# A change to a kernel

A Trainium2 kernel in Tile. Each change is traced through the code before it is run; then its result is given, and at the end why.

## The inputs

From the reference program:

~~~python
D_MODEL = 2048
BATCH = 1
SEQ = 256
DEPTH = 2
N_A_LAYERS = DEPTH // 2
N_B_LAYERS = DEPTH - N_A_LAYERS
EPS = 1e-6
GLA_HEADS = 4
GLA_KEY_DIM = D_MODEL // 2
GLA_VAL_DIM = D_MODEL
GLA_HEAD_K = GLA_KEY_DIM // GLA_HEADS
GLA_HEAD_V = GLA_VAL_DIM // GLA_HEADS
GLA_GATE_RANK = 16
GLA_GATE_NORMALIZER = 16.0
GLA_CHUNK = 64
MOBA_HEADS = 16
MOBA_HEAD_DIM = D_MODEL // MOBA_HEADS
MOBA_BLOCK = 256
MOBA_TOPK = 3
MOBA_Q_CHUNK = 32
REL_BUCKETS = 32
REL_MAX_DISTANCE = 128
FFN_HIDDEN = ((8 * D_MODEL // 3 + 255) // 256) * 256
CONV_WIDTH = 3
kernel_name = "yoco_gla_moba_convffn_t5bias"
_drawn_inputs = setup_inputs
def setup_inputs(seed: int = 0) -> dict:
    key = jax.random.key(seed)
    ks = jax.random.split(key, 21)
    f32 = jnp.float32
    def nrm(k, shape, scale):
        return jax.random.normal(k, shape, f32) * scale
    def gain(k, shape):
        return 1.0 + 0.02 * jax.random.normal(k, shape, f32)
    D, KD, VD, R = D_MODEL, GLA_KEY_DIM, GLA_VAL_DIM, GLA_GATE_RANK
    HD = MOBA_HEADS * MOBA_HEAD_DIM
    F = FFN_HIDDEN
    return {
        "x": nrm(ks[0], (BATCH, SEQ, D), 1.0),
        "gla_norm": gain(ks[1], (N_A_LAYERS, D)),
        "gla_w_in": nrm(ks[2], (N_A_LAYERS, D, 2 * KD + 2 * VD), D ** -0.5),
        "gla_gk_w1": nrm(ks[3], (N_A_LAYERS, D, R), D ** -0.5),
        "gla_gk_w2": nrm(ks[4], (N_A_LAYERS, R, KD), R ** -0.5),
        "gla_gk_b": nrm(ks[5], (N_A_LAYERS, KD), 0.1),
        "gla_o_norm": gain(ks[6], (N_A_LAYERS, GLA_HEAD_V)),
        "gla_w_out": nrm(ks[7], (N_A_LAYERS, VD, D), VD ** -0.5),
        "kv_norm": gain(ks[8], (D,)),
        "kv_w": nrm(ks[9], (D, 2 * HD), D ** -0.5),
        "k_norm_w": gain(ks[10], (MOBA_HEAD_DIM,)),
        "moba_norm": gain(ks[11], (N_B_LAYERS, D)),
        "moba_w_q": nrm(ks[12], (N_B_LAYERS, D, HD), D ** -0.5),
        "moba_q_norm": gain(ks[13], (N_B_LAYERS, MOBA_HEAD_DIM)),
        "moba_w_out": nrm(ks[14], (N_B_LAYERS, HD, D), HD ** -0.5),
        "rel_bias": nrm(ks[15], (REL_BUCKETS, MOBA_HEADS), 0.2),
        "ffn_norm": gain(ks[16], (DEPTH, D)),
        "ffn_w_up": nrm(ks[17], (DEPTH, D, 2 * F), D ** -0.5),
        "ffn_conv_w": nrm(ks[18], (DEPTH, CONV_WIDTH, 2 * F), CONV_WIDTH ** -0.5),
        "ffn_conv_b": nrm(ks[19], (DEPTH, 2 * F), 0.02),
        "ffn_w_down": nrm(ks[20], (DEPTH, F, D), F ** -0.5),
    }
def setup_inputs(seed=0):
    import zlib
    import numpy as np
    out = dict(_drawn_inputs(seed))
    spreads = {}
    factors = {'gla_o_norm': 4.389,
     'kv_norm': 8.0,
     'k_norm_w': 8.0,
     'moba_norm': 8.0,
     'moba_q_norm': 8.0,
     'ffn_norm': 3.051,
     'ffn_conv_b': 3.02,
     'rel_bias': 3.101}
    for name, (base, spread) in spreads.items():
        noise = np.random.default_rng([zlib.crc32(name.encode()), seed]).standard_normal(out[name].shape)
        drawn = base * np.exp(spread * noise) if base else spread * noise
        out[name] = __import__('jax').numpy.asarray(drawn.astype(out[name].dtype))
    for name, factor in factors.items():
        out[name] = (out[name] * factor).astype(out[name].dtype)
    return out
~~~

## The kernel

This version passes the check below.

~~~python
import math
from contextlib import ExitStack, nullcontext
import concourse.bass as bass
import concourse.tile as tile
from concourse import mybir
from concourse._compat import with_exitstack
F32 = mybir.dt.float32
F32R = mybir.dt.float32r
I32 = mybir.dt.int32
AF = mybir.ActivationFunctionType
OP = mybir.AluOpType
AX = mybir.AxisListType
PSUM = bass.MemoryType.PSUM
DRAM = bass.MemoryType.DRAM
D = 2048
S = 256
KT = D // 128
NP = KT // 2
KD = 1024
VD = 2048
GH = 4
HV = VD // GH
MH = 16
F = 5632
FT = F // 128
EPS = 1e-6
NEG = -3.0e38
C_GN, C_KVN, C_MN, C_FN, C_ON, C_KN, C_QN, C_CW = 0, 16, 32, 48, 80, 84, 85, 86
C_CB = C_CW + 2 * 3 * 2 * FT
NC_COLS = C_CB + 2 * 2 * FT
def _order(text):
    return [(int(k.rstrip("+^")), k[len(k.rstrip("+^")):]) for k in text.split()]
EARLY = (1, 3, 5, 7)
ASIDE = (9, 11, 13, 15, 16)
MADE = (9, 11, 13, 17, 15, 16, 19, 12, 14, 10)
FIRST = "0 1+ 2 3^ 4 5+ 7^ 6 9+ 11^ 8 13+ 15^ 10 16+ 17^ 14 19+ 18 12^ 20 21"
ORDERS = [[_order(FIRST), _order("0 2 4 6 1+ 3^ 8 5+ 7^ 10 9+ 11^ 14 13+ 15^ 16+ 18 17^ 19+ 12^ 20 21")],
          [_order(FIRST), _order("0 1+ 3^ 2 5+ 7^ 4 9+ 11^ 6 13+ 15^ 8 16+ 17^ 18 19+ 12^ 14^ 10^ 20 21")]]
def _tail(order):
    return min(3, len(order) - 1 - max(i for i, (_, seven) in enumerate(order) if seven))
class WeightStream:
    AHEAD = 2
    def __init__(self, tc, raw, parts):
        self.tc, self.nc, self.raw, self.parts = tc, tc.nc, raw, parts
        self.chunks, self.halves = [], []
        self.tiles, self.split = {}, {}
        self.n_dma = self.n_split = 0
        self.cuts, self.lead = {}, {}
        self.loads, self.holds, self.between = [], {}, {}
        self.quads, self.slot, self.high = set(), None, None
    def _chunk(self, rows, a, b, *halves, deep=True, slots=False):
        self.halves += [(len(self.chunks), *half, deep) for half in halves]
        self.chunks.append((rows, a, b, slots, len(self.halves) - 1))
    @staticmethod
    def rows(w, g, c0, n=2048):
        return w[g, 128 * c0:128 * (c0 + n)].rearrange("(p c) -> p c", p=128)
    def add(self, w, g, cols, deep):
        for c0 in range(0, cols, 2048):
            n = min(2048, cols - c0)
            self._chunk(self.rows(w, g, c0, n), 0, n, *((o, 1024) for o in range(0, n, 1024)), deep=deep)
    def add_quads(self, w, g, order, parked):
        for i, (_, seven) in enumerate(order):
            rows = self.rows(w, g, 2048 * i)
            self.quads |= {len(self.chunks), len(self.chunks) + bool(seven)}
            if seven:
                self._chunk(rows, 512, 2048, (0, 512), (512, 1024))
                self._chunk(parked[g, i], 0, 2048, (0, 1024), (1024, 1024), slots=seven == "^")
            else:
                self._chunk(rows, 0, 2048, (0, 1024), (1024, 1024))
    def start(self, engine, dst, src):
        d = engine.dma_start(dst, src)
        n = len(self.loads)
        self.loads.append(d.ins)
        if n in self.holds:
            self.tc.add_manual_dep(d.ins, self.loads[self.holds[n]].name,
                                   mybir.DependencyInfo(mybir.DependencyClass.Sync, mybir.DependencyReason.DATA))
        return d
    def queue(self):
        return self.tc.issue_after(self.high.ins) if self.high and self.n_split < 20 else nullcontext()
    def _dma(self, upto):
        while self.n_dma < min(upto, len(self.chunks)):
            rows, a0, b0, slots, _ = self.chunks[self.n_dma]
            if slots:
                t = [self.slot([128, 1024], F32, "sums") for _ in range(2)]
                for i in range(2):
                    self.nc.sync.dma_start(t[i], rows[:, 1024 * i:1024 * i + 1024])
            else:
                t = self.raw.tile([128, 2048], F32, name="wraw")
                for a, b in self.cuts.get(self.n_dma, ((0, b0 - a0),)):
                    self.start(self.nc.sync, t[:, a:b], rows[:, a0 + a:a0 + b])
                    for job in self.lead.get((self.n_dma, a), ()):
                        job()
            self.tiles[self.n_dma] = t
            self.n_dma += 1
    def prefetch(self, i):
        nc = self.nc
        while self.n_split < len(self.halves):
            n = self.n_split
            c, o, width, deep = self.halves[n]
            if n > i + self.AHEAD + deep:
                break
            self._dma(c + 1)
            t = self.tiles[c]
            src = t[o // 1024] if isinstance(t, list) else t[:, o:o + width]
            if deep and n % 4 == 3:
                hi, lo = self.slot([128, 1024], F32R, "whi"), self.slot([128, 1024], F32R, "wlo")
            else:
                hi = self.parts.tile([128, 1024], F32R, name="whi")
                lo = self.parts.tile([128, 1024], F32R, name="wlo")
            for a, b in ((0, 512), (512, 1024)) if n < 4 else ((0, src.shape[1]),):
                with self.queue():
                    self.high = nc.scalar.copy(hi[:, a:b], src[:, a:b])
                for job in self.between.get((n, a), ()):
                    job()
                self.low = nc.vector.tensor_sub(lo[:, a:b], src[:, a:b], hi[:, a:b].bitcast(F32))
            self.split[n] = (hi, lo)
            self.n_split += 1
            if self.chunks[c][-1] == n:
                del self.tiles[c]
                self._dma(c + (6 if c in self.quads else 4))
    def get(self, i, less=0):
        self.prefetch(i - less)
        return self.split.pop(i)
@with_exitstack
def trunk(ctx: ExitStack, tc: tile.TileContext, xT, cst, msk, w1p, w2a, w_k, w_qa, w_v2, w_v, w_g, w_go,
          w_up0, w_dn0, w_kk, w_kv, w_mq, w_mo, w_up1, w_dn1, rel, onehot, out):
    nc = tc.nc
    V, A, T = nc.vector, nc.scalar, nc.tensor
    keep = ctx.enter_context(tc.tile_pool(name="keep", bufs=1))
    big = ctx.enter_context(tc.tile_pool(name="big", bufs=36))
    raw = ctx.enter_context(tc.tile_pool(name="raw", bufs=4))
    parts = ctx.enter_context(tc.tile_pool(name="parts", bufs=3))
    tmp = ctx.enter_context(tc.tile_pool(name="tmp", bufs=6))
    small = ctx.enter_context(tc.tile_pool(name="small", bufs=2))
    acc_ps = ctx.enter_context(tc.tile_pool(name="acc_ps", bufs=3, space=PSUM))
    mis_ps = ctx.enter_context(tc.tile_pool(name="mis_ps", bufs=2, space=PSUM))
    dram = ctx.enter_context(tc.tile_pool(name="dram", bufs=1, space=DRAM))
    def slot(shape, dt, name):
        return big.tile(shape, dt, name=name, tag="slot")
    def temp(name, shape=(128, 2, S), dt=F32):
        return tmp.tile(list(shape), dt, name=name, tag="temp")
    def bank(name, shape):
        return mis_ps.tile(list(shape), F32, name=name, tag="bank")
    ws = WeightStream(tc, raw, parts)
    ahead = [[(g, i) for g, order in enumerate(orders) for i, (_, seven) in enumerate(order) if seven]
             for orders in ORDERS]
    parked = []
    for layer, todo in enumerate(ahead):
        t = dram.tile([len(todo), 128, 2048], F32, name=f"tsum{layer}")
        parked.append({at: t[n] for n, at in enumerate(todo)})
    plan = [(w_v2, 1, 16384), (w_v, 2, 8192), (w_k, 4, 4096), (w_qa, 4, 4096), (w_g, 8, 4096), (w_go, 8, 4096),
            (w_up0, FT, 4096), (w_dn0, 2, None),
            (w_mq, 4, 8192), (w_kk, 4, 8192), (w_kv, 4, 8192), (w_mo, 8, 4096),
            (w_up1, FT, 4096), (w_dn1, 2, None)]
    for w, groups, cols in plan:
        for g in range(groups):
            if cols:
                ws.add(w, g, cols, w in (w_k, w_qa, w_g, w_go, w_up0, w_mo, w_up1))
            else:
                layer = int(w is w_dn1)
                ws.add_quads(w, g, ORDERS[layer][g], parked[layer])
    ws.slot = slot
    hs = [slot([128, 2, 2, S], F32, f"h{p}") for p in range(NP // 2)]
    h = [hs[p // 2][:, p % 2] for p in range(NP)]
    cs = keep.tile([128, NC_COLS], F32, name="cs")
    mk = keep.tile([128, 256], F32, name="mk")
    ones = keep.tile([128, 128], F32R, name="ones")
    one = keep.tile([128, 1], F32, name="one")
    kqw = keep.tile([128, 1], F32, name="kqw")
    mhalf = keep.tile([128, 8], F32, name="mhalf")
    V.memset(ones.bitcast(F32), 1.0)
    idle = slot([128, 512], F32R, "idle")
    nc.gpsimd.memset(idle.bitcast(F32), 0.0)
    junk = bank("junk", (128, 512))
    for _ in range(7):
        T.matmul(junk, ones, idle, start=True, stop=True)
    V.memset(one, 1.0)
    gn = keep.tile([128, KT], F32, name="gn")
    A.dma_start(gn, cst[:, C_GN:C_GN + KT])
    A.preload_act_table_set("natural_log_exp_and_others")
    V.memset(mhalf, -0.5)
    def load_x(p):
        for i in range(2) if p == 0 else (slice(0, 2),):
            ws.start(nc.sync if p else A, h[p][:, i], xT[p].rearrange("a (b c) -> a b c", b=2)[:, i])
    ws.cuts = {0: ((0, 512), (512, 1024), (1024, 1536), (1536, 2048)), 1: ((0, 1024), (1024, 2048)),
               2: ((0, 1024), (1024, 2048))}
    ws.holds = {4: 0, 5: 2, 6: 3, 7: 4, 8: 5, 9: 6, 10: 7, 11: 8, 12: 9, 13: 10, 14: 11, 21: 18, 22: 18, 23: 18, 24: 18}
    for p, at in ((0, (0, 0)), (1, (0, 1024)), (2, (1, 0)), (3, (1, 1024)), (4, (2, 1024)), (5, (3, 0)), (6, (4, 0)),
                  (7, (5, 0))):
        ws.lead.setdefault(at, []).append(lambda p=p: load_x(p))
    w1f = slot([128, KT, 16], F32, "w1f")
    w2s = slot([17, KD], F32, "w2s")
    def load_rest():
        ws.start(nc.sync, w1f.rearrange("a b c -> a (b c)"), w1p)
        ws.start(nc.sync, w2s, w2a)
        ws.start(nc.sync, cs, cst)
        ws.start(nc.sync, mk, msk)
    ws.lead[6, 0] = [load_rest]
    ws._dma(3)
    ident = mk[:, 0:128]
    tri = mk[:, 128:256].bitcast(I32)
    def col(c):
        return gn[:, c - C_GN:c - C_GN + 1] if C_GN <= c < C_GN + KT else cs[:, c:c + 1]
    def make_xw(p, c, name):
        x = slot([128, 2, 2 * S], F32R, name)
        for i in range(2):
            n = col(c + 2 * p + i)
            if p == i == 0 and c == C_GN:
                V.tensor_scalar(x[:, i, :S], h[p][:, i, :], n, None, op0=OP.mult)
            elif c == C_GN:
                with ws.queue():
                    ws.high = A.activation(x[:, i, :S], h[p][:, i, :], AF.Copy, scale=n)
            else:
                A.activation(x[:, i, :S], h[p][:, i, :], AF.Copy, scale=n)
            V.scalar_tensor_tensor(x[:, i, S:], h[p][:, i, :], n, x[:, i, :S].bitcast(F32),
                                   op0=OP.mult, op1=OP.subtract)
        return x
    def add_squares(p, acc):
        if p == 0:
            with ws.queue():
                A.activation(acc, h[p], AF.Square)
        else:
            sq = temp("hsq")
            with ws.queue():
                A.activation(sq, h[p], AF.Square)
            V.tensor_add(acc, acc, sq)
    def rsqrt(dst, src, scale, shape):
        m = temp("rs_m", shape)
        V.tensor_scalar(m, src, scale, EPS, op0=OP.mult, op1=OP.add)
        y = temp("rs_y", shape)
        A.activation(y, m, AF.Ln)
        A.activation(y, y, AF.Exp, scale=-0.5)
        u = temp("rs_u", shape)
        A.activation(u, y, AF.Square)
        V.tensor_mul(u, u, m)
        V.tensor_scalar(u, u, -0.5, 1.5, op0=OP.mult, op1=OP.add)
        V.tensor_mul(dst, y, u)
    def spread_sum(ps, sq):
        halves_ = temp("sum_parts", dt=F32R)
        split(halves_[:, 0], halves_[:, 1], sq)
        for i in range(2):
            T.matmul(ps, ones, halves_[:, i], start=i == 0, stop=i == 1)
    def token_rstd(acc, columns):
        ps = bank("sum_h", (128, S + 2))
        V.tensor_add(acc[:, 0], acc[:, 0], acc[:, 1])
        spread_sum(ps[:, :S], acc[:, 0])
        n = S + 2 if columns else S
        if columns:
            sum_columns(ps[:, S:], acc)
        r = small.tile([128, S + 2], F32, name="rstd_h")
        rsqrt(r[:, :n], ps[:, :n], 1.0 / D, (128, n))
        return r[:, :S], r[:, S:]
    def sum_columns(ps, acc):
        for t in range(2):
            T.matmul(ps[:, t:t + 1], acc[:, 0, 128 * t:128 * t + 128], one, start=True, stop=True)
    def column_rstd(acc):
        ps = bank("sum_h", (128, 2))
        V.tensor_add(acc[:, 0], acc[:, 0], acc[:, 1])
        sum_columns(ps, acc)
        m, r = (small.tile([128, 2], F32, name=n) for n in ("mean_h", "col_h"))
        V.tensor_scalar(m, ps, 1.0 / D, EPS, op0=OP.mult, op1=OP.add)
        nc.gpsimd.tensor_tensor(r, m, mhalf[:, :2], op=OP.pow)
        return r
    cur = [0]
    later = []
    def after(steps, job):
        later.append((cur[0] + steps, job))
    def make_ahead(layer, w, first, every):
        def work(at):
            t = raw.tile([128, 2048], F32, name="wraw")
            b12, b11, b22, b21 = (t[:, 512 * i:512 * i + 512] for i in range(4))
            jobs = [lambda: V.tensor_sub(b22, b22, b12), lambda: V.tensor_sub(b12, b12, b11),
                    lambda: V.tensor_add(b11, b22, b11), lambda: V.tensor_sub(b21, b21, b11)]
            nc.sync.dma_start(t, ws.rows(w, at[0], 2048 * at[1]))
            for i, job in enumerate(jobs):
                after(4 + i, job)
            after(8, lambda: nc.gpsimd.dma_start(parked[layer][at], t))
        for i, at in enumerate(ahead[layer]):
            after(first + every * i, lambda at=at: work(at))
    def step(less=0):
        due = [job for at, job in later if at <= cur[0]]
        later[:] = [(at, job) for at, job in later if at > cur[0]]
        for job in due:
            job()
        halves_ = ws.get(cur[0], less)
        cur[0] += 1
        return halves_
    def gemm(xs, kts):
        ps = acc_ps.tile([128, 2, 512], F32, name="acc")
        for q0 in range(0, kts, 8):
            two = [step(), step(1)]
            tiles_ = [(q0 + 4 * i + k, b, i, k * 256 + b * 128) for i in range(2) for k in range(4) for b in range(2)]
            for kt, b, i, c in tiles_:
                T.matmul(ps[:, b, :], two[i][0][:, c:c + 128], xs(kt), start=kt == 0, stop=False)
            for kt, b, i, c in tiles_:
                T.matmul(ps[:, b, :S], two[i][1][:, c:c + 128], xs(kt)[:, :S], start=False, stop=kt == kts - 1)
        ws.prefetch(cur[0])
        return ps
    def gemm_tok(xs, groups=1):
        out_ = [acc_ps.tile([128, 2, 512], F32, name="acc") for _ in range(groups)]
        for q0 in range(0, KT, 2):
            for ps in out_:
                hi, lo = step()
                for ks in ((0,), (1,)) if cur[0] < 5 and groups > 1 else ((0, 1),):
                    tiles_ = [(q0 + k, t, k * 512) for k in ks for t in range(2)]
                    for x0 in (0, S):
                        for kt, t, c in tiles_:
                            T.matmul(ps[:, t, :], xs(kt)[:, x0 + 128 * t:x0 + 128 * t + 128], hi[:, c:c + 512],
                                     start=kt == 0 and x0 == 0, stop=False)
                    for kt, t, c in tiles_:
                        T.matmul(ps[:, t, :], xs(kt)[:, 128 * t:128 * t + 128], lo[:, c:c + 512],
                                 start=False, stop=kt == KT - 1)
        ws.prefetch(cur[0])
        return out_ if groups > 1 else out_[0]
    def rows(xs):
        return lambda kt: xs[kt // 2][:, kt % 2, :]
    def both(ps, name):
        t = temp(name)
        A.copy(t, ps[:, :, S:])
        V.tensor_add(t, t, ps[:, :, :S])
        return t
    def bc(r):
        return r[:, None, :S].to_broadcast([128, 2, S])
    def residual(ps, p):
        V.tensor_add(h[p], h[p], ps[:, :, S:])
        V.tensor_add(h[p], h[p], ps[:, :, :S])
    def split(dst_hi, dst_lo, src):
        A.copy(dst_hi, src)
        V.tensor_sub(dst_lo, src, dst_hi.bitcast(F32))
    class Norm:
        def __init__(self, c, name, rows=True, columns=False):
            self.c, self.name, self.rows, self.columns, self.xs = c, name, rows, columns, []
            self.acc = keep.tile([128, 2, S], F32, name="acc_sq", tag="acc_sq")
        def operand(self, p):
            self.xs.append(make_xw(p, self.c, self.name))
        def feed(self, p):
            self.operand(p)
            add_squares(p, self.acc)
        def close(self):
            if self.rows:
                self.rstd, self.col = token_rstd(self.acc, self.columns)
            else:
                self.col = column_rstd(self.acc)
    make_ahead(0, w_dn0, 24, 11)
    nrm = Norm(C_GN, "xw", columns=True)
    ws.between = {(0, 0): [lambda: nrm.operand(0)], (1, 512): [lambda: nrm.operand(1)]}
    ws.prefetch(0)
    for p in range(2, NP):
        after(2 * p - 3, lambda p=p: nrm.operand(p))
    for p in range(NP):
        after(8 + p, lambda p=p: add_squares(p, nrm.acc))
    after(17, nrm.close)
    xs = rows(nrm.xs)
    vg0 = [slot([128, 2, 512], F32R, f"vg0{hd}") for hd in range(GH)]
    vg1 = [slot([128, 2, 512], F32, f"vg1{i}") for i in range(2)]
    vg = [(vg0[hd], vg1[hd // 2][:, hd % 2, :]) for hd in range(GH)]
    def v_out(v, ps, n):
        r0, r1 = (n.col[:, t:t + 1] for t in range(2))
        A.activation(v[0][:, 0, :], ps[:, 0, :], AF.Copy, scale=r0)
        V.scalar_tensor_tensor(v[0][:, 1, :], ps[:, 0, :], r0, v[0][:, 0, :].bitcast(F32),
                               op0=OP.mult, op1=OP.subtract)
        A.activation(v[1], ps[:, 1, :], AF.Copy, scale=r1)
    def mix(out_, v, n, ph, pl, p1):
        vh, vl = v[0][:, 0, n:n + 128], v[0][:, 1, n:n + 128]
        T.matmul(out_, vh, ph, start=True, stop=False)
        T.matmul(out_, vh, pl, start=False, stop=False)
        T.matmul(out_, vl, ph, start=False, stop=False)
        T.matmul(out_[:, 128:], v[1][:, n:n + 128], p1, start=False, stop=True)
    w1s = [slot([128, 8, 128], F32R, f"w1s{i}") for i in range(2)]
    w2t = slot([81, KD], F32R, "w2t")
    zst = slot([81, S], F32R, "zst")
    for t in w1s + [w2t, zst]:
        nc.gpsimd.memset(t.bitcast(F32), 0.0)
    smask = slot([128, 2 * S], F32, "smask")
    nc.gpsimd.memset(smask, 1.0)
    nc.gpsimd.memset(smask.rearrange("p (c j) -> p c j", j=64)[:, :, 0:1], 0.0)
    zaug = slot([17, S], F32, "zaug")
    nc.gpsimd.memset(zaug, 1.0)
    la = [slot([128, 2, 2 * S], F32, f"la{i}") for i in range(2)]
    ng = [slot([128, 2, 2 * S], F32, f"ng{i}") for i in range(2)]
    bt = [slot([128, 2, 2 * S], F32, f"bcum{i}") for i in range(2)]
    bcum = [bt[hd // 2][:, hd % 2].rearrange("p (a b) -> p a b", a=2) for hd in range(GH)]
    def gate_rank():
        zps = bank("z", (128, 512))
        for kt in range(KT):
            T.matmul(zps, w1s[kt // 8][:, kt % 8, :], xs(kt), start=kt == 0, stop=kt == KT - 1)
        zt, zl = temp("zt", (16, S)), temp("zl", (16, S))
        A.copy(zt, zps[:16, S:])
        A.copy(zl, zps[32:48, :S])
        V.tensor_add(zt, zt, zl)
        V.tensor_add(zt, zt, zps[:16, :S])
        V.tensor_mul(zaug[:16, :], zt, nrm.rstd[:16, :S])
        A.copy(zst[0:17], zaug)
        A.copy(zst[32:49], zaug)
        V.tensor_sub(zst[64:81], zaug, zst[0:17].bitcast(F32))
    def gate_logits(hd):
        gp = bank("gk", (128, 2, S))
        for i in range(2):
            T.matmul(gp[:, i, :], w2t[:, (2 * hd + i) * 128:(2 * hd + i + 1) * 128], zst,
                     start=True, stop=True)
        gp = gp.rearrange("p a b -> p (a b)")
        A.activation(la[hd // 2][:, hd % 2], gp, AF.Abs)
        A.activation(ng[hd // 2][:, hd % 2], gp, AF.Relu, scale=-1.0 / 16.0)
    def gate_decay():
        for i in range(2):
            A.activation(la[i], la[i], AF.Exp, scale=-1.0)
        for i in range(2):
            A.activation(la[i], la[i], AF.Ln, bias=1.0)
            V.scalar_tensor_tensor(la[i], la[i], -1.0 / 16.0, ng[i], op0=OP.mult, op1=OP.subtract)
        for hd in range(GH):
            V.tensor_tensor_scan(bt[hd // 2][:, hd % 2], smask, la[hd // 2][:, hd % 2], 0.0, OP.mult, OP.add)
    def gate_split():
        for i in range(2):
            split(w1s[i][:, :, :16], w1s[i][:, :, 32:48], w1f[:, 8 * i:8 * i + 8, :])
        A.copy(w2t[0:17], w2s)
        A.copy(w2t[64:81], w2s)
        V.tensor_sub(w2t[32:49], w2s, w2t[0:17].bitcast(F32))
    after(12, gate_split)
    after(19, gate_rank)
    for hd in range(GH):
        after(21 + hd, lambda hd=hd: gate_logits(hd))
    after(26, gate_decay)
    for hd, ps in enumerate(gemm_tok(xs, 2)):
        after(2 * hd + 1, lambda hd=hd, ps=ps: v_out(vg[hd], ps, nrm))
    for hd in (2, 3):
        ps = gemm_tok(xs)
        after(0, lambda hd=hd, ps=ps: v_out(vg[hd], ps, nrm))
    def chunks(t):
        return t.rearrange("p a (c j) -> p a c j", j=64)
    def tiles(t):
        return t.rearrange("p a (c j) -> p a c j", j=128)
    kie, qq, dec = [], [], []
    for hd in range(GH):
        ps = gemm(xs, KT)
        rstd = nrm.rstd
        k = both(ps, "k")
        V.tensor_mul(k, k, bc(rstd))
        b = bcum[hd]
        d = small.tile([128, 2, 4], F32, name="dec", bufs=4)
        last = chunks(b)[:, :, :, 63:64]
        A.activation(d[:, :, :, None], last, AF.Exp)
        ke = slot([128, 2, 2, 2, 128], F32, "kie")
        qk = slot([128, 2, 2 * S], F32, "qq")
        eb = temp("eb")
        A.activation(eb, b, AF.Exp, scale=-1.0)
        V.tensor_mul(ke[:, :, :, 0, :], tiles(k), tiles(eb))
        A.copy(ke[:, :, :, 1, 64:], ke[:, :, :, 0, 64:])
        db = temp("db")
        V.tensor_sub(chunks(db), last.to_broadcast([128, 2, 4, 64]), chunks(b))
        A.activation(db, db, AF.Exp)
        V.tensor_mul(ke[:, :, :, 1, :64], tiles(k)[:, :, :, :64], tiles(db)[:, :, :, :64])
        V.tensor_mul(qk[:, :, 384:448], ke[:, :, 0, 1, :64], d[:, :, 1:2].to_broadcast([128, 2, 64]))
        V.tensor_mul(qk[:, :, 448:512], k[:, :, 64:128], db[:, :, 64:128])
        kie.append(ke)
        qq.append(qk)
        dec.append(d)
    att = slot([128, 2, 512], F32, "att")
    nc.gpsimd.memset(att, 0.0)
    attr = slot([128, 2, 2, S], F32R, "attr")
    rstd_o = slot([128, GH, S], F32, "rstd_o")
    heads = [{} for _ in range(GH)]
    def gla_scores(hd):
        ke, qk = kie[hd], qq[hd]
        sp = bank("sT", (128, 384))
        jobs = [(0, 64, lambda a: ke[:, a, 0, 0, :], 0), (64, 128, lambda a: ke[:, a, 0, 1, :], 64),
                (128, 256, lambda a: qk[:, a, 384:512], 256),
                (256, 320, lambda a: ke[:, a, 1, 0, :], 128), (320, 384, lambda a: ke[:, a, 1, 1, :], 192)]
        for c0, c1, lhs, q0 in jobs:
            for a in range(2):
                T.matmul(sp[:, c0:c1], lhs(a), qk[:, a, q0:q0 + c1 - c0], start=a == 0, stop=a == 1)
        at = att[:, hd % 2, :]
        for c0 in (0, 256):
            V.copy_predicated(at[:, c0:c0 + 128], tri, sp[:, c0:c0 + 128])
        A.copy(at[:, 128:256], sp[:, 128:256])
        split(attr[:, hd % 2, 0], attr[:, hd % 2, 1], at[:, 0:256])
    def gla_values(hd):
        at, v = att[:, hd % 2, :], vg[hd]
        o = slot([128, 4, S], F32, "o")
        sq = slot([128, 4, S], F32, "osq")
        for c in range(2):
            op = bank("oT", (128, 2, S))
            for i in range(2):
                n = (2 * c + i) * 128
                mix(op[:, i, :], v, n, attr[:, hd % 2, 0], attr[:, hd % 2, 1], at[:, 256:384])
            A.copy(o[:, 2 * c:2 * c + 2, :], op)
            A.activation(sq[:, 2 * c:2 * c + 2, :], op, AF.Square)
        V.tensor_add(sq[:, 0:2, :], sq[:, 0:2, :], sq[:, 2:4, :])
        V.tensor_add(sq[:, 0, :], sq[:, 0, :], sq[:, 1, :])
        heads[hd]["o"], heads[hd]["sq"] = o, sq
    def gla_norm(hd):
        sq = heads[hd].pop("sq")
        rp = bank("sum_o", (128, S))
        spread_sum(rp, sq[:, 0, :])
        r = rstd_o[:, hd, :]
        rsqrt(r, rp, 1.0 / HV, (128, S))
        heads[hd]["r"] = r
    for hd in range(GH):
        ps = gemm(xs, KT)
        q = both(ps, "q")
        V.scalar_tensor_tensor(q, q, 1.0 / 16.0, bc(rstd), op0=OP.mult, op1=OP.mult)
        eb = temp("eb")
        A.activation(eb, bcum[hd], AF.Exp)
        qk = qq[hd]
        V.tensor_mul(qk[:, :, :S], q, eb)
        A.copy(qk[:, :, 256:320], qk[:, :, 128:192])
        V.tensor_mul(qk[:, :, 320:384], qk[:, :, 192:256], dec[hd][:, :, 2:3].to_broadcast([128, 2, 64]))
        for lag, job in ((2, gla_scores), (4, gla_values), (6, gla_norm)):
            after(lag, lambda job=job, hd=hd: job(hd))
    go = []
    for hd in range(GH):
        for c in range(2):
            ps = gemm(xs, KT)
            g = both(ps, "g")
            V.tensor_mul(g, g, bc(rstd))
            A.activation(g, g, AF.Silu)
            V.tensor_mul(g, g, bc(heads[hd]["r"]))
            for i in range(2):
                V.scalar_tensor_tensor(g[:, i, :], heads[hd]["o"][:, 2 * c + i, :], col(C_ON + 2 * c + i),
                                       g[:, i, :], op0=OP.mult, op1=OP.mult)
            gx = slot([128, 2, 2 * S], F32R, "go")
            split(gx[:, :, :S], gx[:, :, S:], g)
            go.append(gx)
    def project(xs, kts, norms):
        for p in range(NP):
            ps = gemm(xs, kts)
            residual(ps, p)
            for n in norms:
                n.feed(p)
        for n in norms:
            after(2, n.close)
    combos = {}
    rooms = []
    aside = dram.tile([2, len(ASIDE), 128, 768], F32R, name="aside")
    def room(k, hid_k, kept):
        n = len(combos)
        if n % 4 < 3:
            rooms.append(slot([128, 4, 2, 128], F32R, "comb"))
            combos[k] = [(rooms[-1][:, f, 0], rooms[-1][:, f, 1]) for f in range(3)]
        else:
            combos[k] = [(c[:, 3, 0], c[:, 3, 1]) for c in rooms[-3:]]
        combos[k].append((hid_k[:, 0, 128:S], hid_k[:, 0, S + 128:]) if kept else
                         (rooms[-1][:, 3, 0], rooms[-1][:, 3, 1]))
        return rooms[-1] if n % 4 < 3 else None
    def sums(halves_):
        (a0, a1), (b0, b1) = halves_
        t = temp("comb", (128, 4, 128))
        V.tensor_add(t[:, 0], a1, b1)
        V.tensor_sub(t[:, 1], t[:, 0], a0)
        V.tensor_sub(t[:, 2], a0, a1)
        V.tensor_sub(t[:, 3], b0, t[:, 1])
        return t
    def combine(k, hid_k, halves_, kept=True):
        t = sums(halves_)
        own = room(k, hid_k, kept)
        if own is not None and not kept:
            return split(own[:, :, 0], own[:, :, 1], t)
        if own is not None:
            split(own[:, 0:3, 0], own[:, 0:3, 1], t[:, 0:3])
        else:
            for f in range(3):
                split(*combos[k][f], t[:, f])
        split(*combos[k][3], t[:, 3])
    def put_aside(layer, k, hid_k, halves_):
        t = sums(halves_)
        c = slot([128, 3, 2, 128], F32R, "aside")
        split(c[:, :, 0], c[:, :, 1], t[:, 0:3])
        nc.gpsimd.dma_start(aside[layer, ASIDE.index(k)], c.rearrange("a b c d -> a (b c d)"))
        split(hid_k[:, 0, 128:S], hid_k[:, 0, S + 128:], t[:, 3])
    def take_back(layer, k, hid_k):
        own = room(k, hid_k, True)
        nc.gpsimd.dma_start(own[:, 0:3].rearrange("a b c d -> a (b c d)"), aside[layer, ASIDE.index(k)])
    def combine_parts(k, hid, kept):
        t = temp("whole")
        V.tensor_add(t, hid[k][:, :, :S], hid[k][:, :, S:])
        combine(k, hid[k], [(t[:, i, :128], t[:, i, 128:]) for i in range(2)], kept)
    def ffn(layer, nrm, then):
        xs = rows(nrm.xs)
        hid = []
        combos.clear()
        whole = [None, None]
        cw = C_CW + layer * 3 * 2 * FT
        cb = C_CB + layer * 2 * FT
        for j in range(FT):
            ps = gemm(xs, KT)
            t = both(ps, "up")
            V.tensor_mul(t, t, bc(nrm.rstd))
            au = temp("au")
            for i in range(2):
                n = i * FT + j
                A.activation(au[:, i, :], t[:, i, :], AF.Identity, bias=col(cb + n),
                             scale=col(cw + 2 * 2 * FT + n))
                V.scalar_tensor_tensor(au[:, i, 1:], t[:, i, :S - 1], col(cw + 2 * FT + n), au[:, i, 1:],
                                       op0=OP.mult, op1=OP.add)
                V.scalar_tensor_tensor(au[:, i, 2:], t[:, i, :S - 2], col(cw + n), au[:, i, 2:],
                                       op0=OP.mult, op1=OP.add)
            A.activation(au[:, 0, :], au[:, 0, :], AF.Silu)
            V.tensor_mul(au[:, 0, :], au[:, 0, :], au[:, 1, :])
            if j % 2 == 0:
                hid.append(slot([128, 2, 2 * S], F32R, "hid"))
            split(hid[-1][:, j % 2, :S], hid[-1][:, j % 2, S:], au[:, 0, :])
            whole[j % 2] = (au[:, 0, :128], au[:, 0, 128:])
            if j % 2 and j // 2 in EARLY:
                combine(j // 2, hid[-1], whole)
            if j % 2 and j // 2 in ASIDE:
                put_aside(layer, j // 2, hid[-1], whole)
        then(hid)
    def down(layer, hid, ready, jobs):
        sevens = [{k for k, seven in order if seven} for order in ORDERS[layer]]
        done = set(EARLY)
        for b, order in enumerate(ORDERS[layer]):
            new = [k for k, seven in order if seven and k not in done]
            done |= set(new)
            todo = dict(jobs.get(b, {}))
            new.sort(key=MADE.index)
            for i, k in enumerate(new):
                kept = k in sevens[-1]
                todo.setdefault(i, []).append(
                    (lambda k=k: take_back(layer, k, hid[k])) if k in ASIDE else
                    (lambda k=k, kept=kept: combine_parts(k, hid, kept)))
            low = acc_ps.tile([128, 2, 512], F32, name="acc")
            p = {2: low[:, 0], 3: low[:, 1], 4: bank("p4", (128, 512)), 8: bank("p8", (128, 512))}
            left = dict.fromkeys(range(1, 9), 0)
            for k, seven in order:
                for n in ((1, 5, 7, 6, 4, 3, 2) if seven else (2, 3, 4, 8, 2, 3, 4, 8)):
                    left[n] += 3
            begun = set()
            def prods(*todo):
                w = step()
                for n, _, _ in todo:
                    if n not in p:
                        two = acc_ps.tile([128, 2, 512], F32, name="acc")
                        p.update({n: two[:, 0], {1: 6, 5: 7}[n]: two[:, 1]})
                for xi, wi in ((0, 0), (1, 0), (0, 1)):
                    for n, x, f in todo:
                        left[n] -= 1
                        T.matmul(p[n], x[xi], w[wi][:, 512 * f:512 * f + 512], start=n not in begun, stop=left[n] == 0)
                        begun.add(n)
            def part(k, i, t):
                x = hid[k][:, i, 128 * t:]
                return x[:, :128], x[:, S:S + 128]
            def comb(k, f):
                return combos[k][f]
            last = max(i for i, (k, seven) in enumerate(order) if seven)
            tail = [k for k, _ in order[len(order) - _tail(order):]]
            for i, (k, seven) in enumerate(order[:len(order) - len(tail)]):
                for job in todo.get(i, ()):
                    job()
                if seven:
                    prods((1, part(k, 0, 0), 0))
                    prods((3, comb(k, 3), 0), (2, part(k, 1, 0), 1))
                    prods((6, comb(k, 1), 1), (5, comb(k, 0), 0))
                    prods((7, comb(k, 2), 0), (4, part(k, 1, 1), 1))
                else:
                    for a in range(2):
                        prods(*((n, part(k, a, t), f)
                                for n, t, f in ((2, 0, a), (3, 0, 1 - a), (4, 1, a), (8, 1, 1 - a))))
                if i == last:
                    sums = ready(b, p)
            for f, (n0, n1) in enumerate(((2, 4), (3, 8))):
                for i, k in enumerate(tail):
                    for job in todo.get((f, i), ()):
                        job()
                    prods(*((n, part(k, a, t), a) for a in range(2) for n, t in ((n0, 0), (n1, 1))))
                if f:
                    ws.prefetch(cur[0])
                sums(f, (n0, n1))
    def u_sums(p, r):
        u3 = temp("u3", (128, 512))
        if r is None:
            r = [temp(f"c{i}", (128, 512)) for i in (0, 1)] + [u3, temp("c3", (128, 512))]
            A.copy(r[0], p[1])
            V.tensor_add(r[1], r[0], p[6])
            V.tensor_add(u3, r[1], p[7])
            V.tensor_add(r[1], r[1], p[5])
            V.tensor_add(r[3], u3, p[5])
            return r
        u2 = temp("u2", (128, 512))
        A.copy(u2, p[1])
        V.tensor_add(r[0], r[0], p[1])
        V.tensor_add(u2, u2, p[6])
        V.tensor_add(u3, u2, p[7])
        V.tensor_add(r[2], r[2], u3)
        V.tensor_add(u2, u2, p[5])
        V.tensor_add(u3, u3, p[5])
        V.tensor_add(r[1], r[1], u2)
        V.tensor_add(r[3], r[3], u3)
        return r
    hscr = dram.tile([2, 128, D], F32, name="hscr")
    def turn_h(c, t):
        tp = bank("hT", (128, 512))
        for i in range(4):
            T.transpose(tp[:, 128 * i:128 * i + 128], h[2 * c + i // 2][:, i % 2, 128 * t:128 * t + 128], ident)
        x = temp("hT", (128, 512))
        A.copy(x, tp)
        nc.gpsimd.dma_start(hscr[t, :, 512 * c:512 * c + 512], x)
    def last_down(hid):
        def ready(b, p):
            r = []
            for t in range(2):
                for c in range(2):
                    x = temp("res", (128, 512))
                    nc.gpsimd.dma_start(x, hscr[t, :, 1024 * b + 512 * c:1024 * b + 512 * c + 512])
                    r.append(x)
            u_sums(p, r)
            def end(c, ns):
                for t, n in enumerate(ns):
                    x = r[2 * t + c]
                    V.tensor_add(x, x, p[n])
                    c0 = 1024 * b + 512 * c
                    (A if n == 8 else nc.sync).dma_start(out[t, :, c0:c0 + 512], x)
            return end
        down(1, hid, ready, {})
    hspill = dram.tile([NP, 128, 2 * S], F32, name="hspill")
    def park(p):
        nc.gpsimd.dma_start(hspill[p], h[p].rearrange("a b c -> a (b c)"))
    def first_down(hid, nrm):
        blocks = {}
        def ready(b, p):
            blocks[b] = r = u_sums(p, None)
            def end(c, ns):
                for t, n in enumerate(ns):
                    V.tensor_add(r[2 * t + c], r[2 * t + c], p[n])
            return end
        def back(q, where):
            r = blocks[q // 4]
            tp = where()
            c, i0 = q % 4 // 2, q % 2 * 2
            for i in range(2):
                for t in range(2):
                    T.transpose(tp[:, i, 128 * t:128 * t + 128],
                                r[2 * t + c][:, 128 * (i0 + i):128 * (i0 + i) + 128], ident)
            V.tensor_add(h[q], h[q], tp)
        def load_back(m):
            hs[m] = slot([128, 2, 2, S], F32, "h")
            for q in (2 * m, 2 * m + 1):
                h[q] = hs[m][:, q % 2]
                nc.gpsimd.dma_start(h[q], hspill[q].rearrange("a (b c) -> a b c", b=2))
        pair = []
        def in_acc():
            if not pair:
                two = acc_ps.tile([128, 2, 512], F32, name="acc")
                pair.extend(two[:, i].rearrange("p (a b) -> p a b", a=2) for i in range(2))
            return pair.pop(0)
        jobs = {}
        for i, job, n in ((0, load_back, 0), (0, load_back, 1), (2, back, 0), (2, back, 1), (3, back, 2), (3, back, 3),
                          (4, nrm.feed, 0), (6, nrm.feed, 1), (8, nrm.feed, 2), (10, nrm.feed, 3),
                          (15, load_back, 2), (16, load_back, 3)):
            jobs.setdefault(i, []).append(lambda job=job, n=n: job(n, in_acc) if job is back else job(n))
        down(0, hid, ready, {1: jobs})
        def last_back(q):
            back(q, lambda: bank("hf", (128, 2, S)))
            nrm.feed(q)
        for q in range(4, NP):
            after(q - 3, lambda q=q: last_back(q))
        after(5, nrm.close)
    n_ffn = Norm(C_FN, "xw")
    project(rows(go), KT, [n_ffn])
    for p in range(NP):
        after(6 + 2 * p, lambda p=p: park(p))
    n_q = Norm(C_MN, "xw", rows=False, columns=True)
    ffn(0, n_ffn, lambda hid: first_down(hid, n_q))
    with tc.issue_after(ws.low.ins):
        V.scalar_tensor_tensor(kqw, col(C_KN), 128.0 ** -0.5, col(C_QN), op0=OP.mult, op1=OP.mult)
    bias = []
    def bias_rows():
        oh = slot([32, 384], F32, "oh")
        rl = small.tile([32, MH], F32, name="rl", bufs=1)
        nc.gpsimd.dma_start(oh, onehot)
        nc.gpsimd.dma_start(rl, rel)
        bp = bank("biasrow", (MH, 384))
        T.matmul(bp, rl, oh, start=True, stop=True)
        brow = temp("brow", (MH, 384))
        A.copy(brow, bp)
        V.memset(brow[:, 0:127], NEG)
        bscr = dram.tile([MH, 384], F32, name="bscr")
        nc.gpsimd.dma_start(bscr, brow)
        for g in range(4):
            t = slot([128, 4, S], F32, "bias")
            s = bscr[:]
            nc.gpsimd.dma_start(t, bass.AP(tensor=s.tensor, offset=s.offset + 4 * g * 384,
                                           ap=[[1, 128], [384, 4], [1, S]]))
            bias.append(t)
    def head_norm(ps, name):
        t_, sq = slot([128, 2, 512], F32, name), slot([128, 2, 512], F32, "hsq")
        for t in range(2):
            r = n_q.col[:, t:t + 1]
            A.activation(sq[:, t, :], ps[:, t, :], AF.Square, scale=r)
            A.activation(t_[:, t, :], ps[:, t, :], AF.Copy, scale=r)
        ss = small.tile([128, 8], F32, name="ss")
        V.tensor_reduce(ss, sq.rearrange("p t (h d) -> p (t h) d", d=128), axis=AX.X, op=OP.add)
        V.tensor_scalar(ss, ss, 1.0 / 128, EPS, op0=OP.mult, op1=OP.add)
        rr = small.tile([128, 8], F32, name="rr")
        nc.gpsimd.tensor_tensor(rr, ss, mhalf, op=OP.pow)
        u = t_.rearrange("p t (h d) -> p (t h) d", d=128)
        V.tensor_mul(u, u, rr[:, :, None].to_broadcast([128, 8, 128]))
        return t_
    def features(t_, c, f, scale, c0):
        tp = bank("tr", (128, 2, S))
        for i in range(2):
            for t in range(2):
                T.transpose(tp[:, i, 128 * t:128 * t + 128],
                            t_[:, t, (2 * c + i) * 128:(2 * c + i + 1) * 128], ident)
        whole, halves_ = f[0][:, 2 * c:2 * c + 2, :], f[1][c]
        A.activation(whole, tp[:, :, :128], AF.Copy, scale=scale)
        hi, lo = halves_[:, :, 0, :], halves_[:, :, 1, :]
        A.activation(hi, tp[:, :, c0:], AF.Copy, scale=scale)
        V.scalar_tensor_tensor(lo, tp[:, :, c0:], scale, hi.bitcast(F32), op0=OP.mult, op1=OP.subtract)
    qf, kf, ox = [], [], []
    pts = [None] * MH
    p0s, p1s = [], []
    def softmax(hd):
        (q0, q1), (k0, k1) = qf[hd // 4], kf[hd // 4]
        q1, k1 = q1[hd // 2 % 2][:, hd % 2], k1[hd // 2 % 2][:, hd % 2]
        sp = bank("s", (128, 384))
        T.matmul(sp[:, 0:128], q0[:, hd % 4, :], k0[:, hd % 4, :], start=True, stop=True)
        for i, (a, b) in enumerate(((0, 0), (0, 1), (1, 0))):
            T.matmul(sp[:, 128:384], q1[:, a, :], k1[:, b, :], start=i == 0, stop=i == 2)
        s = temp("s", (128, 384))
        st = small.tile([128, 4], F32, name="st")
        bt = bias[hd // 4][:, hd % 4, :]
        for t, (c0, c1) in enumerate(((0, 128), (128, 384))):
            n = c1 - c0
            rev = bass.AP(tensor=bt.tensor, offset=bt.offset + n - 1, ap=[bt.ap[0], [-1, n]])
            V.tensor_tensor_reduce(s[:, c0:c1], sp[:, c0:c1], rev, -1.0, 3.0e38, OP.add, OP.min,
                                   st[:, t:t + 1])
            A.activation(s[:, c0:c1], s[:, c0:c1], AF.Exp, bias=st[:, t:t + 1], scale=-1.0,
                         accum_out=st[:, 2 + t:3 + t])
        V.reciprocal(st[:, 2:4], st[:, 2:4])
        for t, (c0, c1) in enumerate(((0, 128), (128, 384))):
            V.tensor_scalar(s[:, c0:c1], s[:, c0:c1], st[:, 2 + t:3 + t], None, op0=OP.mult)
        pts[hd] = s
    def turn(hd):
        s = pts[hd]
        tp = bank("pT", (128, 384))
        for c in range(3):
            T.transpose(tp[:, 128 * c:128 * c + 128], s[:, 128 * c:128 * c + 128], ident)
        if hd % 8 == 0:
            p1s.append(slot([128, 8, 128], F32, "p1"))
        if hd % 2 == 0:
            p0s.append(slot([128, 2, 2, S], F32R, "p0"))
        split(p0s[-1][:, hd % 2, 0], p0s[-1][:, hd % 2, 1], tp[:, :256])
        A.copy(p1s[-1][:, hd % 8], tp[:, 256:])
    def values(v, p):
        op = bank("o", (128, 2, S))
        for i in range(2):
            hd = 2 * p + i
            p0 = p0s[p][:, i]
            mix(op[:, i, :], v, (hd % 4) * 128, p0[:, 0], p0[:, 1], p1s[hd // 8][:, hd % 8])
        o = slot([128, 2, 2 * S], F32R, "ox")
        split(o[:, :, :S], o[:, :, S:], op)
        ox.append(o)
    xkv = []
    make_ahead(1, w_dn1, 6, 10)
    after(12, bias_rows)
    for p in range(NP):
        after(26 + p, lambda p=p: xkv.append(make_xw(p, C_KVN, "xkv")))
    xs = rows(n_q.xs)
    for g in range(4):
        ps = gemm_tok(xs)
        t_ = head_norm(ps, "q")
        if g % 2 == 0:
            q8 = slot([128, 8, 128], F32, "q0")
        q1 = slot([128, 4, 2, 128], F32R, "q1")
        f = (q8[:, g % 2 * 4:g % 2 * 4 + 4], (q1[:, 0:2], q1[:, 2:4]))
        qf.append(f)
        for c in range(2):
            after(3 + c, lambda t_=t_, c=c, f=f: features(t_, c, f, 1.0, 128))
    xs = rows(xkv)
    for g in range(4):
        ps = gemm_tok(xs)
        t_ = head_norm(ps, "k")
        if g % 2 == 0:
            k8 = slot([128, 8, 128], F32, "k0")
        f = (k8[:, g % 2 * 4:g % 2 * 4 + 4], [slot([128, 2, 2, S], F32R, f"k1{c}") for c in range(2)])
        kf.append(f)
        for c in range(2):
            after(3 + c, lambda t_=t_, c=c, f=f: features(t_, c, f, kqw, 0))
        for i in range(4):
            after(5 + i, lambda i=i, g=g: softmax(4 * g + i))
            after(7 + i, lambda i=i, g=g: turn(4 * g + i))
    for g in range(4):
        ps = gemm_tok(xs)
        if g % 2 == 0:
            vm1 = slot([128, 2, 512], F32, "vm1")
        v = (slot([128, 2, 512], F32R, "vm0"), vm1[:, g % 2, :])
        v_out(v, ps, n_q)
        for c in range(2):
            after(1 + c, lambda v=v, p=2 * g + c: values(v, p))
    n_ffn = Norm(C_FN + KT, "xw")
    project(rows(ox), KT, [n_ffn])
    for c in range(4):
        for t in range(2):
            after(6 + 2 * (2 * c + t), lambda c=c, t=t: turn_h(c, t))
    ffn(1, n_ffn, last_down)
def _chunks(w):
    import numpy as np
    g, _, n = w.shape
    full = n // 2048 * 2048
    body = w[:, :, :full].reshape(g, 128, full // 2048, 2048).transpose(0, 2, 1, 3).reshape(g, -1)
    return np.ascontiguousarray(np.concatenate([body, w[:, :, full:].reshape(g, -1)], axis=1))
def _groups(w, width):
    k, n = w.shape
    return _chunks(w.reshape(k // 128, 128, n // width, width).transpose(2, 1, 0, 3)
                   .reshape(n // width, 128, -1))
def _both_groups(w):
    k, _ = w.shape
    return _chunks(w.reshape(k // 256, 2, 128, 2, 512).transpose(2, 0, 3, 1, 4).reshape(1, 128, -1))
def _quads(w, orders):
    import numpy as np
    k, n = w.shape
    q = w.reshape(k // 256, 2, 128, n // 1024, 2, 512).transpose(3, 2, 0, 1, 4, 5)
    q = np.stack([q[..., 0, 0, :], q[..., 0, 1, :], q[..., 1, 1, :], q[..., 1, 0, :]], axis=3)
    rows_ = []
    for g, order in enumerate(orders):
        n_tail = _tail(order)
        body = np.concatenate([q[g][:, k][:, [1, 0, 2, 3] if seven else [0, 1, 2, 3]].reshape(128, -1)
                               for k, seven in order[:-n_tail]], axis=1)
        tail = q[g][:, [k for k, _ in order[-n_tail:]]]
        tail = tail[:, :, [0, 3, 1, 2]].reshape(128, n_tail, 2, 2, 512).transpose(0, 2, 1, 3, 4)
        rows_.append(np.concatenate([body, tail.reshape(128, -1)], axis=1))
    return _chunks(np.stack(rows_))
def _pairs(w):
    k, n = w.shape
    j = n // 256
    return _chunks(w.reshape(k // 128, 128, 2, j, 128).transpose(3, 1, 0, 2, 4).reshape(j, 128, -1))
def _buckets():
    import numpy as np
    d = np.arange(256)
    big = 16 + (np.log(np.maximum(d, 1).astype(np.float32) / np.float32(16))
                / np.float32(math.log(8.0)) * np.float32(16)).astype(np.int32)
    b = np.where(d < 16, d, np.minimum(big, 31))
    oh = np.zeros((32, 384), np.float32)
    oh[b, 127 + d] = 1.0
    return oh
def kernel(**inputs):
    import numpy as np
    import concourse.bacc as bacc
    from concourse.bass_utils import run_bass_kernel_spmd
    a = {k: np.asarray(v) for k, v in inputs.items()}
    def cols(v):
        return np.ascontiguousarray(v.reshape(-1, 128).T)
    def slab(t):
        return np.ascontiguousarray(t.reshape(NP, 2, 128, S).transpose(0, 2, 1, 3)).reshape(NP, 128, 2 * S)
    cst = np.concatenate(
        [cols(a["gla_norm"][0]), cols(a["kv_norm"]), cols(a["moba_norm"][0]), cols(a["ffn_norm"][0]),
         cols(a["ffn_norm"][1]), cols(a["gla_o_norm"][0]), cols(a["k_norm_w"]), cols(a["moba_q_norm"][0])]
        + [cols(a["ffn_conv_w"][l]) for l in range(2)] + [cols(a["ffn_conv_b"][l]) for l in range(2)], axis=1)
    win = a["gla_w_in"][0]
    i = np.arange(128)
    msk = np.concatenate([np.eye(128, dtype=np.float32),
                          (i[None, :] >= i[:, None]).astype(np.float32)], axis=1)
    arrays = {
        "xT": slab(np.ascontiguousarray(a["x"][0].T)),
        "cst": np.ascontiguousarray(cst),
        "msk": np.ascontiguousarray(msk),
        "w1p": np.ascontiguousarray(a["gla_gk_w1"][0].reshape(KT, 128, 16).transpose(1, 0, 2)).reshape(128, -1),
        "w2a": np.ascontiguousarray(np.concatenate([a["gla_gk_w2"][0], a["gla_gk_b"]], axis=0)),
        "w_k": _groups(win[:, KD:2 * KD], 256),
        "w_qa": _groups(win[:, :KD], 256),
        "w_v2": _both_groups(win[:, 2 * KD:2 * KD + VD // 2]),
        "w_v": _groups(win[:, 2 * KD + VD // 2:2 * KD + VD], 512),
        "w_g": _groups(win[:, 2 * KD + VD:], 256),
        "w_go": _groups(a["gla_w_out"][0], 256),
        "w_up0": _pairs(a["ffn_w_up"][0]),
        "w_dn0": _quads(a["ffn_w_down"][0], ORDERS[0]),
        "w_kk": _groups(a["kv_w"][:, :D], 512),
        "w_kv": _groups(a["kv_w"][:, D:], 512),
        "w_mq": _groups(a["moba_w_q"][0], 512),
        "w_mo": _groups(a["moba_w_out"][0], 256),
        "w_up1": _pairs(a["ffn_w_up"][1]),
        "w_dn1": _quads(a["ffn_w_down"][1], ORDERS[1]),
        "rel": np.ascontiguousarray(a["rel_bias"]),
        "onehot": _buckets(),
    }
    nc = bacc.Bacc("TRN2", target_bir_lowering=False, num_devices=1, dynamic_dma_scratch_size=2048)
    args = [nc.dram_tensor(n, v.shape, mybir.dt.from_np(v.dtype), kind="ExternalInput").ap()
            for n, v in arrays.items()]
    args.append(nc.dram_tensor("out_0_dram", (2, 128, D), F32, kind="ExternalOutput").ap())
    with tile.TileContext(nc, schedule_with_timeline_sim=True) as tc:
        trunk(tc, *args)
    r = run_bass_kernel_spmd(nc, [arrays], core_ids=[0])
    y = np.asarray(r.results[0]["out_0_dram"])
    return np.ascontiguousarray(y.reshape(1, S, D))
~~~

## The check

Each version is built for the chip and then run in the instruction-level simulator with its race detector on. The run must end, and the outputs must be finite and agree with the reference within bounds. A version can fail by a data race, a semaphore race, a deadlock, NaN or inf, wrong values, a read of memory that it has not written, or a refusal by the build. The simulator fills memory that was never written with NaN and refuses most reads of bytes that still belong to an earlier tile. Tile gives a tile its slot at its first write; tiles of one tag take their slots in the order in which the code first writes them, while other ready work may be reordered; a deadlock over slots is found when the kernel is built.

## Change 1, to the kernel above

~~~diff
--- before.py
+++ after.py
@@ -182,11 +182,11 @@
     def load_x(p):
         for i in range(2) if p == 0 else (slice(0, 2),):
             ws.start(nc.sync if p else A, h[p][:, i], xT[p].rearrange("a (b c) -> a b c", b=2)[:, i])
-    ws.cuts = {0: ((0, 512), (512, 1024), (1024, 1536), (1536, 2048)), 1: ((0, 1024), (1024, 2048)),
-               2: ((0, 1024), (1024, 2048))}
-    ws.holds = {4: 0, 5: 2, 6: 3, 7: 4, 8: 5, 9: 6, 10: 7, 11: 8, 12: 9, 13: 10, 14: 11, 21: 18, 22: 18, 23: 18, 24: 18}
-    for p, at in ((0, (0, 0)), (1, (0, 1024)), (2, (1, 0)), (3, (1, 1024)), (4, (2, 1024)), (5, (3, 0)), (6, (4, 0)),
-                  (7, (5, 0))):
+    ws.cuts = {0: ((0, 512), (512, 1024), (1024, 1536), (1536, 2048)), **dict.fromkeys(range(1, 5), ((0, 1024), (1024, 2048)))}
+    ws.holds = {4: 0, 5: 1, 6: 3, 7: 4, 8: 6, 9: 6, 10: 7, 11: 8, 12: 9, 13: 10, 14: 11, 15: 12, 16: 13, 17: 14, 18: 15,
+                19: 16, 20: 17, 21: 17, 22: 18, 23: 19, 24: 19, 25: 19, 26: 19}
+    for p, at in ((0, (0, 0)), (1, (0, 1024)), (2, (1, 1024)), (3, (2, 1024)), (4, (3, 1024)), (5, (4, 1024)),
+                  (6, (5, 0)), (7, (6, 0))):
         ws.lead.setdefault(at, []).append(lambda p=p: load_x(p))
     w1f = slot([128, KT, 16], F32, "w1f")
     w2s = slot([17, KD], F32, "w2s")
@@ -195,7 +195,7 @@
         ws.start(nc.sync, w2s, w2a)
         ws.start(nc.sync, cs, cst)
         ws.start(nc.sync, mk, msk)
-    ws.lead[6, 0] = [load_rest]
+    ws.lead[6, 0].append(load_rest)
     ws._dma(3)
     ident = mk[:, 0:128]
     tri = mk[:, 128:256].bitcast(I32)
~~~

### Trace

1. The hunks, in order.
   - `ws.cuts`: chunk 0 keeps four pieces and chunks 1 to 4 get two pieces of 1024 columns. This touches tag `wraw`, 4 slots.
   - `ws.holds`: new pairs of load numbers, now up to 26. These are sync edges between DMAs.
   - Lead table: x slabs 2 to 7 move to (1,1024), (2,1024), (3,1024), (4,1024), (5,0), (6,0). This touches `h[p]` in tag `slot`.
   - `ws.lead[6, 0]` is appended to instead of assigned.

2. Cuts. `_dma` runs `for a, b in self.cuts.get(self.n_dma, ((0, b0 - a0),))`. Chunks 0 to 7 come from `(w_v2, 1, 16384)`, each 2048 wide. Pieces (0,1024) and (1024,2048) cover a whole tile. Halves read `t[:, o:o + width]` with o = 0 or 1024, so every byte read is written. Closed.

3. Lead keys. Each must equal an (n_dma, a) that occurs, or its slab is never loaded. (0,0) and (0,1024) are piece starts of chunk 0. a = 1024 exists for chunks 1 to 4 under the new cuts. Chunks 5 and 6 have a = 0 by default. All eight slabs load once. Does `.append` find a list? Slab 7 made key (6,0) through `setdefault`, so yes; `load_rest` runs after `load_x(7)`.

4. Load numbers, counted through `start`.
   - Chunk 0: w 0, x0 1 and 2 (ACT queue), w 3, w 4, x1 5, w 6.
   - Chunk 1: w 7, w 8, x2 9. Chunk 2: w 10, w 11, x3 12.
   - Chunk 3: w 13, w 14, x4 15. Chunk 4: w 16, w 17, x5 18.
   - Chunk 5: w 19, x6 20. Chunk 6: w 21, x7 22, then w1f, w2s, cs, mk as 23 to 26.
   
   The last hold key is 26, which agrees. Every target is smaller than its key (5:1, 8:6, 20:17, 22:18, 26:19), so `self.loads[self.holds[n]]` exists and all edges point backward.

5. Is any slab read before it is written in trace order? `_dma(3)` loads x0 to x3. `prefetch(0)` splits halves 0, 1, 2; half 1 ends chunk 0 and calls `_dma(4)`, giving x4. Operands 0 and 1 run in `between`, after x0 and x1. Before jobs at step s, halves through s+1 are split.
   - Operand 2 at step 1: x2 present. Operand 3 at step 3: x3 present. Operand 4 at step 5: x4 present.
   - Half 3 is split in step 1, `_dma(5)` brings x5, needed at step 7.
   - Half 5 in step 3, `_dma(6)` brings x6, needed at step 9.
   - Half 7 in step 5, `_dma(7)` brings x7 and the constants. Operand 7 is at step 11, `gate_split` at 12, `add_squares(7)` at 15.
   
   `col` for C_GN reads `gn`, loaded apart. Closed by `after(2 * p - 3, ...)`.

6. Can slots and holds close a cycle? Chunk 4 takes the slot of chunk 0, released by splits 0 and 1. These need loads 0, 3, 4, 6, and between them on ACT operand 0 needs x0. None is behind chunk 4. Chunk 5 needs splits 2 and 3; split 3 needs a `parts` slot, hence the matmuls of step 0, which use operand 0. Operand 2, ahead of split 3, needs load 9. Chunk 6 needs splits 4 and 5; split 5 waits for the matmuls of step 2 (operand 1), and ACT has operand 3 ahead of it, which needs load 12. Loads 19 and 21 are held by 16 and 17, both earlier. x7 comes after chunk 6 in the code, but its first reader comes at step 11, after split 12. No cycle.

7. Tag `slot`: first writes move for `h2` and `h3`; `h3` now comes with load 20. Tiles made in this phase: 4 h, idle, 8 xw, w1f, w2s, 4 vg0, 2 vg1, 2 w1s, w2t, zst, smask, zaug, 6 of la/ng/bcum. That is 33, under 36, so moved writes wait for no release.

8. Do the holds weaken an order? An added dependency weakens none. Removed pairs such as 5:2 and 8:5 were throttles: x1 and x0 readers depend on their own DMAs through Tile's tracking. Two DMAs into one `wraw` tile hit disjoint columns. The Trainium skill's DMA page says queue order does not order data and the full completion count does; each reader waits on completion of its own pieces, so the new piece split is safe. Loads 16, 17, 19, 21 now carry a hold on top of a slot wait; the printed lines show no limit on that.

9. Weighing. Arithmetic is unchanged and no fault was found. The riskiest new access is operand 5's read of x5, loaded behind chunk 4's second piece; `_dma(c + 4)` in step 1 puts it well before step 7. The forecast is a pass.

Verdict before the run: it passes the check (chance of passing: 95 in 100).

### Result

The version passed the check. It also gave the right result on a Trainium2 chip.

## Why change 1 passed

A near version read memory that it had not written, or went out of bounds:

~~~text
RuntimeError: Attempt to read data for sbuf tensor h3_86 (id: 9) accessed memory that's uninitialized
~~~

From that version to this one:

~~~diff
--- before.py
+++ after.py
@@ -196,5 +196,5 @@
         ws.start(nc.sync, cs, cst)
         ws.start(nc.sync, mk, msk)
-    ws.lead[6, 0] = [load_rest]
+    ws.lead[6, 0].append(load_rest)
     ws._dma(3)
     ident = mk[:, 0:128]
~~~

The change moves slab 7 to key `(6, 0)`, the same key under which `load_rest` is queued. The passing line `ws.lead[6, 0].append(load_rest)` extends the list that `setdefault(at, []).append(...)` made, so `load_x(7)` runs and then `load_rest` loads `w1f`, `w2s`, `cs` and `mk`.

In the near version, `ws.lead[6, 0] = [load_rest]` replaces that list. Slabs 6 and 7 share tile `h3`; slab 6 arrives at (5, 0), while nothing writes the second half, `h[7]`. The message names `h3_86` as uninitialized, which fits exactly. The reader is not named; likely it is `nrm.operand(7)` or `add_squares(7, nrm.acc)`. Before the change the assignment was harmless, because slab 7 sat at (5, 0) and no other job used (6, 0).

The other keys also hold: a = 1024 is a piece start for chunks 1 to 4 only because `ws.cuts` now splits chunks 3 and 4 as well. The loads up to the constants are numbered 0 to 26 (later weight chunks count on from 27), and every hold points backward. The deciding rule comes from the code: a lead job runs only if its list still contains it when that piece starts, and each slab has just one load job here. The message confirms what a lost job does.

The trace in hindsight. Step 3 decided it: it asked whether each lead key occurs and whether `.append` finds a list, and closed both. The recount of step 4 agrees: x7 is load 22 and the constants are 23 to 26.

Step 7 is incomplete: "First writes move for `h2` and `h3`". `h1` moves too, since slab 2 goes from (1, 0), load 8, to (1, 1024), load 9. Its count of 33 tiles under 36 stands, so the conclusion does too.

Step 8's "the printed lines show no limit on that" rests on builder code that is left out; the pass settles it for this build. The pass also settles the cycle doubt of step 6. The correct result on the chip is reported separately from the simulator pass.

To carry over. When a change moves a job to another key of a table of job lists, look for every later assignment to that key: an assignment that was harmless on an unused key drops the moved job. Also check that each key still matches a piece start.
